# A change to a kernel

A Trainium2 kernel in raw Bass. Each change is traced through the code before it is run; then its result is given, and at the end why.

## The inputs

From the reference program:

~~~python
D_MODEL = 1024
BATCH = 1
SEQ = 256
DEPTH = 2
GRID_W = 64
CTX_LEN = 256
N_EVEN = (DEPTH + 1) // 2
N_ODD = DEPTH // 2
EPS = 1e-6
ROPE_HEAD_DIM = 64
ROPE_FREQS = ROPE_HEAD_DIM // 4
ROPE_BASE = 10000.0
SC_WIDTH = D_MODEL // 2
DA_HEADS = 4
DA_HEAD_DIM = ROPE_HEAD_DIM
DA_V_DIM = 2 * DA_HEAD_DIM
DA_QK_WIDTH = DA_HEADS * 2 * DA_HEAD_DIM
DA_WIDTH = DA_HEADS * DA_V_DIM
Q_BLOCK = 128
EVEN_SPLITS = (SC_WIDTH, 2 * SC_WIDTH, 3 * SC_WIDTH, 3 * SC_WIDTH + DA_QK_WIDTH, 3 * SC_WIDTH + 2 * DA_QK_WIDTH)
EVEN_IN = 3 * SC_WIDTH + 2 * DA_QK_WIDTH + DA_WIDTH
EVEN_OUT = SC_WIDTH + DA_WIDTH
POOL_WINDOWS = (2, 4, 8, 16)
POOL_RADII = tuple(w // 2 for w in POOL_WINDOWS)
POOL_GROUPS = 4
POOL_WIDTH = D_MODEL // 2
POOL_GROUP_DIM = POOL_WIDTH // POOL_GROUPS
RET_HEADS = 4
RET_QK_DIM = ROPE_HEAD_DIM
RET_V_DIM = 2 * RET_QK_DIM
RET_QK_WIDTH = RET_HEADS * RET_QK_DIM
RET_WIDTH = RET_HEADS * RET_V_DIM
RET_CHUNK = 128
ODD_OUT = POOL_WIDTH + RET_WIDTH
TOP_K = 4
def setup_inputs(seed=0):
    out = dict(first_inputs(seed))
    for name, value in second_inputs(seed + 1).items():
        if name != "x":
            out[name + "_2"] = value
    return out
def setup_inputs(seed=0):
    import zlib
    import numpy as np
    out = dict(_drawn_inputs(seed))
    spreads = {}
    factors = {'da_q_norm': 5.52,
     'da_k_norm': 4.811,
     'da_lq1': 7.666,
     'da_lk1': 8.0,
     'da_lq2': 6.449,
     'da_lk2': 8.0,
     'da_subln_g': 2.728,
     'pool_scale': 3.641,
     'ret_gn_g': 6.269,
     'ffn_conv_b': 8.0,
     'g_post_mix_2': 2.937,
     'attn_norm_w_2': 2.945,
     'hgrn_lb_2': 3.703,
     'hgrn_norm_w_2': 6.402,
     'g_post_ffn_2': 4.393,
     'b_router_2': 4.231,
     'b_gu_2': 8.0,
     'b_down_2': 8.0}
    for name, (base, spread) in spreads.items():
        noise = np.random.default_rng([zlib.crc32(name.encode()), seed]).standard_normal(out[name].shape)
        drawn = base * np.exp(spread * noise) if base else spread * noise
        out[name] = __import__('jax').numpy.asarray(drawn.astype(out[name].dtype))
    for name, factor in factors.items():
        out[name] = (out[name] * factor).astype(out[name].dtype)
    return out
~~~

## The kernel

This version passes the check below. Parts that the changes do not touch are left out, as marked.

~~~python
from contextlib import ExitStack
import numpy as np
import concourse.bass as bass
from concourse import mybir
ALU = mybir.AluOpType
ACT = mybir.ActivationFunctionType
AX = mybir.AxisListType
F32 = mybir.dt.float32
I32 = mybir.dt.int32
P = 128
D = 1024
DC = D // P
S = 256
T2 = 512
# ... lines 15 to 20 left out
MAXB = S * 4 // CAP + NE
# ... lines 22 to 25 left out
GUC = 8
# ... lines 27 to 83 left out
def program(nc, xin, vec, tab, late, brouter, mod_w, ev_w_in, ev_w_out, od_w_in, od_w_out, pool_w,
            ffn_w_up, ffn_w_down, w_ada, w_in2, w_out2, w_router, w_gu, w_down, out):
    with ExitStack() as ctx:
        def sb(name, shape, dt=F32):
            return ctx.enter_context(nc.sbuf_tensor(name, shape, dt))
        def sem(name):
            return ctx.enter_context(nc.semaphore(name))
        wring = sb("wring", [P, RING, SLOT])
        xT = sb("xT", [P, DC, T2])
        hT = sb("hT", [P, DC, T2])
        big = sb("big", [P, 24, T2])
        tmp = sb("tmp", [P, 6, T2])
        vecs = sb("vecs", [P, NV])
        tabs = sb("tabs", [P, NT])
        modv = sb("modv", [P, 3, 48, 2])
        gsc = sb("gsc", [P, 6, DC, 2])
        cs = sb("cs", [P, DC, 32])
        sel = sb("sel", [P, 64])
        sm = sb("sm", [P, 128])
        brow = sb("brow", [1, NE])
        rows = sb("rows", [P, 2, 256])
        topi = sb("topi", [P, 8], mybir.dt.uint32)
        wr = sb("wr", [P, DC, NE])
        routes = rows.rearrange("p a b -> p (a b)")[:, 0:2 * (MAXB + 1) + 2 * NE + 1].bitcast(I32)
# ... lines 108 to 111 left out
        bank = [ctx.enter_context(nc.psum_tensor(f"bank{i}", [P, 512], F32)) for i in range(8)]
        def V(name, a=0, b=None):
            at, n = VOFF[name]
            return vecs[:, at + a:at + (n if b is None else b)]
        def V1(name, i=0):
            return V(name, i, i + 1)
# ... lines 118 to 123 stand in the diff
        lncnt, invc = [[late_row(i) for i in r] for r in (range(2, 4), range(4, 8))]
        def Qh(h):
            return big[:, h, :]
        def Kh(h):
            return big[:, 4 + h, :]
        def Vt(tt):
# ... lines 130 to 134 left out
        bank_full = [sem(f"bank_full{i}") for i in range(8)]
# ... lines 136 to 139 left out
        def G(name):
            if name not in names:
                names[name] = sem(name)
            return names[name]
        turn = {}
# ... lines 145 to 149 left out
        ring_use = [[0, -1] for _ in range(RING)]
        def place():
            i = min(range(ring_now[0]), key=lambda i: ring_use[i][1])
# ... lines 153 to 156 left out
        def full(eng, key):
            b, n = turn[key]
            eng.wait_ge(bank_full[b], n + 1)
            return bank[b]
        def freed(eng, key):
            b, n = turn[key]
            eng.wait_ge(bank_free[b], n + 1)
        def release(ins, key):
            ins.then_inc(bank_free[turn[key][0]], 1)
        block = ctx.enter_context(nc.Block())
        def colsrc(w, c0, n=256, k0=0, k1=8):
            return (w[128 * k0:128 * k1, c0:c0 + n].rearrange("(k p) n -> p k n", p=P), (k1 - k0) * n)
# ... lines 169 to 242 left out
        extra, light, blocks, past, lights, key, scratch, before, fewer = [
# ... lines 244 to 264 left out
        def pair_banks(i, half):
            return [bank[4 * (i % 2) + x][:, 0:half] for x in range(4)]
        PAIR_SLOT = {}
        SUMMED = [(0, 5)] + [(1, part) for part in range(5)] + [(2, 1), (2, 2)]
        at_half = [wring[:, NARROW + i // 2, D * (i % 2):D * (i % 2) + D] for i in range(10)]
        MODW = at_half[0:3]
        LATEW, LATE_SUM = [wring[:, 9, 0:D], wring[:, 9, D:], wring[:, 10, 0:D]], [wring[:, 11, 0:D], wring[:, 11, D:]]
# ... lines 272 to 285 left out
        def _(pe):
            pending = [0]
            def mm(o, l, r, start, stop, inc=None):
                ins = pe.matmul(o, l, r, start=start, stop=stop, skip_group_check=True)
                if inc is not None:
                    ins.then_inc(inc, 1)
                elif pending[0]:
                    ins.then_inc(w_used, 1)
                    pending[0] -= 1
                return ins
            def claim(key, b=None):
                if b is None:
                    b = ringbank[0] % 4
                    ringbank[0] += 1
                turn[key] = (b, turns[b])
                if turns[b]:
                    pe.wait_ge(bank_free[b], turns[b])
                turns[b] += 1
                return bank[b], bank_full[b]
            def slot(src):
                stream.append(src)
                i, uses = place()
                pe.wait_ge(w_full[i], 16 * (uses + 1))
                return wring[:, i, :]
            def done():
                pending[0] += 1
            def stat(key, mat, srcs, waits):
                bk, fl = claim(key)
                for i, s in enumerate(srcs):
                    waits(i)
                    last = i == len(srcs) - 1
                    mm(bk[:, 0:s.shape[-1]], mat, s, i == 0, last, fl if last else None)
            def norm(n):
                T = NORM[n][2]
                if n in SUMS_FIRST:
                    def squares(i):
                        if i == 0:
                            pe.wait_ge(G("squares_summed"), 5 * (SUMS_FIRST.index(n) + 1))
                        else:
# ... lines 325 to 331 stand in the diff
                if n in IN_NORM:
                    modulation(*IN_NORM[n])
                if n == 1:
                    turn_rows(0, 5)
            seen = [0]
            def hwait(n, c):
                if DC * n + c + 1 > seen[0]:
                    seen[0] = DC * n + c + 1
                    if c % 2 == 0:
                        pe.wait_ge(G("h_even"), 4 * n + c // 2 + 1)
                    elif c % 4 == 1:
                        pe.wait_ge(G("h_pool"), 2 * n + c // 4 + 1)
                    else:
                        pe.wait_ge(G("h_own"), 2 * n + c // 4 + 1)
            def modulation(m, part):
                w = (mod_w[0], mod_w[1], w_ada[0])[m].rearrange("(p t) n -> p t n", t=8)
                bk, fl = claim(("mr", m, part), 7)
                for s in range(4):
                    ws = slot((w[:, 2 * s:2 * s + 2, D * part:D * part + D], 2048)).rearrange("p (k n) -> p k n", k=2)
                    for k in range(2):
                        t = 2 * s + k
                        for g in range(4):
# ... lines 354 to 359 stand in the diff
                if i == 0:
                    pe.wait_ge(G("sel_set"), 1)
                pe.wait_ge(G("mod_acc"), summed[8 * i + 8])
                bk, fl = claim(("mr", m, part), 4 + part % 2)
                for x, acc in enumerate(ws):
                    last = x == len(ws) - 1
                    w = 2 if m == 2 else x
                    for g in range(4):
                        mm(bk[32 * g:32 * g + 32, 0:256], sel[:, 32 - w:64 - w], acc[:, 256 * g:256 * g + 256],
                           x == 0, last, fl if last and g == 3 else None)
            def turn_rows(m, part):
                freed(pe, ("mr", m, part))
                bk, fl = claim(("mod", m, part), 6 if m == 0 or (m == 1 and part % 2 == 0) else 7)
                for i in range(2):
                    ins = pe.transpose(bk[:, P * i:P * i + P], rows[:, part % 2, P * i:P * i + P], ident)
                ins.then_inc(fl, 1)
            def project(keys, src, n, T, wait=True, first=0, tok0=0):
                ws = slot(src).rearrange("p (k n) -> p k n", k=8)
                for cc, key in enumerate(keys):
                    bk, fl = claim(key)
                    for k in range(DC):
                        if wait:
                            hwait(n, k)
                        mm(bk[:, 0:T], ws[:, k, P * cc:P * cc + P], hT[:, k, tok0:tok0 + T],
                           k == 0, k == DC - 1, fl if k == DC - 1 else None)
                done()
            def project_rows(tag, w, c0, n, tiles, cols=range(2)):
                for s in cols:
                    ws = slot(colsrc(w, c0 + 256 * s)).rearrange("p (k n) -> p k n", k=8)
                    for tt in tiles:
                        bk, fl = claim((tag, s, tt))
                        for k in range(DC):
                            hwait(n, k)
                            mm(bk[:, 0:256], hT[:, k, P * tt:P * tt + P], ws[:, k, :],
                               k == 0, k == DC - 1, fl if k == DC - 1 else None)
                    done()
            def contract(tag, w, srcs, T, waits, behind=None, between=None):
                ng = (len(srcs) + 7) // 8
                for pair in range(4):
                    b2 = [claim((tag, 2 * pair + cc)) for cc in range(2)]
                    for g in range(ng):
                        k0, k1 = 8 * g, min(8 * g + 8, len(srcs))
                        ws = slot(colsrc(w, 256 * pair, 256, k0, k1)).rearrange("p (k n) -> p k n", n=256)
                        for cc in range(2):
                            for k in range(k0, k1):
# ... lines 405 to 407 left out
                                mm(b2[cc][0][:, 0:T], ws[:, k - k0, P * cc:P * cc + P], srcs[k],
# ... lines 409 to 411 left out
                        done()
                    if between:
                        between(pair)
            def ffn_seven(l, T):
# ... lines 416 to 435 left out
                for i in range(NPAIR):
# ... lines 437 to 442 left out
                    own[i] = slot(colsrc(ffn_w_up[l], FFN * (i % 2) + 256 * (i // 2))).rearrange("p (k n) -> p k n", k=8)
# ... lines 444 to 446 left out
                    if i == 0:
                        for k in range(4):
                            hwait(n, k)
# ... lines 450 to 452 left out
                    if i == 0:
                        for k in range(4, 8):
                            hwait(n, k)
# ... lines 456 to 470 left out
                def between(pair):
                    if pair == 0:
                        turn_rows(*IN_NORM[n])
# ... lines 474 to 478 left out
                    if pair == 1:
                        turn_rows(1, 0)
                        reduce(1, 1)
                        reduce(1, 2)
                    if pair == 2:
                        turn_rows(1, 1)
                        turn_rows(1, 2)
                        reduce(1, 3)
                        reduce(1, 4)
                def between_late(pair):
                    if pair == 1:
                        reduce(2, 1)
                    if pair == 2:
                        turn_rows(2, 1)
                        reduce(2, 2)
                    if pair == 3:
                        turn_rows(2, 2)
                pe.wait_ge(G(f"st_out{l}"), NPAIR - 1)
                pe.wait_ge(G(f"st_c11{l}"), NPAIR - 1)
                contract(("dn", l), ffn_w_down[l], [big[:, j, 0:T] for j in range(FC)], T,
                         lambda j: pe.wait_ge(G(f"st_act{l}"), j + 1), late, between)
                ring_now[0] = RING
# ... lines 501 to 513 stand in the diff
            win = ev_w_in[0]
            def qk_stat(c):
                freed(pe, ("qk", c))
                stat(("qks", c), bd64, [tmp[:, c % 2, :]], lambda i: None)
            def qk_rot(c):
# ... lines 519 to 538 stand in the diff
                k0 = 0 if qt < 2 else S
                for m in range(2):
                    bk, fl = claim(("s", u, m), 4 + m)
                    mm(bk[:, 0:T2 - k0], Qh(h)[64 * m:64 * m + 64, P * qt:P * qt + P],
                       Kh(h)[64 * m:64 * m + 64, k0:T2], True, True, fl)
            def turn_p(u):
# ... lines 545 to 547 left out
                bk, fl = claim(("pt", u), 6)
                for i in range(nk):
                    ins = pe.transpose(bk[:, P * i:P * i + P], tmp[:, 2 * (u % 2), P * i:P * i + P], ident)
                ins.then_inc(fl, 1)
            def pv(u):
# ... lines 553 to 555 left out
                bk, fl = claim(("o", u))
                for i in range(nk):
                    mm(bk[:, 0:P], Vt(4 - nk + i)[:, P * h:P * h + P], tmp[:, 4 + u % 2, P * i:P * i + P],
                       i == 0, i == nk - 1, fl if i == nk - 1 else None)
            def fill(u, held):
                ws = held.rearrange("p (k n) -> p k n", k=8)
                if u < 4:
                    bk, fl = claim(("v0", 1, u))
                    for k in range(DC):
                        mm(bk[:, 0:256], hT[:, k, P * u:P * u + P], ws[:, k, :], k == 0, k == DC - 1,
                           fl if k == DC - 1 else None)
                else:
                    part, j = FILL[u]
                    bk, fl = claim(("g", part, j))
                    for k in range(DC):
                        mm(bk[:, :], ws[:, k, P * (j % 2):P * (j % 2) + P], hT[:, k, :], k == 0, k == DC - 1,
                           fl if k == DC - 1 else None)
            for u in range(len(UNITS) + 2):
                if u < len(UNITS):
                    scores(u)
                    if u == 0:
                        held = slot(colsrc(win, 2560 + 256))
                    elif u >= 4 and u % 2 == 0:
                        part, j = FILL[u]
                        held = slot(colsrc(win, 512 * part + P * j))
                    fill(u, held)
                    if u == 3 or (u >= 4 and u % 2):
                        done()
# ... lines 584 to 587 left out
            for h in range(4):
                stat(("os", h), ones, [hT[:, h, :]], lambda i: pe.wait_ge(G("o_squared"), h + 1))
# ... lines 590 to 595 left out
            turn_rows(1, 3)
            turn_rows(1, 4)
            norm(2)
            win = od_w_in[0]
# ... lines 600 to 603 left out
            for i in range(4):
                key = ("rk", i) if i < 2 else ("rq", i - 2)
# ... lines 606 to 642 left out
            ws = slot((pool_w[0].rearrange("g c d -> c g d"), 512))
# ... lines 644 to 655 left out
            win = w_in2[0]
# ... lines 657 to 776 left out
            for k in range(DC):
                s = k % 4
                hwait(5, k)
# ... lines 780 to 846 left out
            def gate_up(ts, e, first=None):
                for t in ts:
                    ws = wslot(t, e)
# ... lines 850 to 858 left out
            def down(e, n, ss=range(4)):
                for s in ss:
                    if s < 2:
                        pe.wait_ge(G("m_ac"), 2 * n + s - 1)
                    ws = wslot(GUC + s, e).rearrange("p (j n) -> p j n", j=2)
# ... lines 864 to 922 left out
            with pe.Fori(1, nblk) as b:
# ... lines 924 to 927 left out
                flip(bank[7], SGS.rearrange("p t s -> p (t s)"), 2, G("m_gt"))
# ... lines 929 to 944 left out
            flip(bank[7], SGS.rearrange("p t s -> p (t s)"), 2, G("m_gt"))
# ... lines 946 to 949 left out
            for n, c in enumerate((0, 1, 2, 3, 6, 7, 4, 5)):
# ... lines 951 to 954 left out
                mm(bank[4][:, 0:S], ones, hT[:, c, 0:S], n == 0, n == DC - 1, G("fin_stat") if n == DC - 1 else None)
        @block.scalar
        def _(act):
# ... lines 958 to 962 left out
            def A(o, i, f, **kw):
                return act.activation(o, i, f, **kw)
            def rstd(key, o, n, width):
                bk = full(act, key)
                r = A(o, bk[:, 0:width], ACT.Ln, scale=1.0 / n, bias=C("eps"))
                release(r, key)
                freed(act, key)
                return A(o, o, ACT.Exp, scale=-0.5)
            def logs():
                act.preload_act_table_set("natural_log_exp_and_others")
            def norm_root(n, ready):
                m, part, T = NORM[n]
                if n in (0, 2, 4):
                    logs()
# ... lines 977 to 987 stand in the diff
                                scale=gsc[:, n, c, hf:hf + 1], bias=modv[:, m, 8 * part + c, hf:hf + 1])
                    ins.then_inc(G("h_even"), 1)
                if n in IN_NORM:
                    take_rows(*IN_NORM[n])
            def norm(n, ready):
                norm_root(n, ready)
                if n == 1:
                    take_rows(0, 5)
                norm_affine(n)
            def ffn_seven(l, T):
                half = T // 2
                for i in range(NPAIR + 1):
                    if i < NPAIR:
# ... lines 1001 to 1003 left out
                        A(PART[i % 2][0][:, 0:half], pair_banks(i, half)[0], ACT.Copy).then_inc(G(f"st_p1{l}"), 1)
# ... lines 1005 to 1014 left out
                    if i < NPAIR:
# ... lines 1016 to 1021 left out
                        A(COUT[i % 2][:, 0, 0:half], pair_banks(i, half)[0], ACT.Copy).then_inc(G(f"st_c11{l}"), 1)
# ... lines 1023 to 1026 left out
            in_rows = {}
            def take_rows(m, part):
                bk = full(act, ("mr", m, part))
                if part % 2 in in_rows:
                    full(act, in_rows[part % 2])
                in_rows[part % 2] = ("mod", m, part)
                release(A(rows[:, part % 2, :], bk[:, 0:256], ACT.Copy), ("mr", m, part))
            act.dma_start(vecs[:, 0:VLATE], vec[:, 0:VLATE]).then_inc(G("vecs_in"), 16)
            act.dma_start(tabs[:, 0:TLATE], tab[:, 0:TLATE]).then_inc(G("tabs_in"), 16)
            act.wait_ge(G("vecs_in"), 16)
# ... lines 1037 to 1052 stand in the diff
                rstd(("qks", c), tmp[:, 2 + c % 2, :], 64, T2).then_inc(G("qk_rstd"), 1)
            for c in range(8):
                bk = full(act, ("qk", c))
                if c >= 2:
                    full(act, ("qks", c - 2))
                A(big[:, c, :], bk[:, :], ACT.Copy)
                release(A(tmp[:, c % 2, :], bk[:, :], ACT.Square), ("qk", c))
# ... lines 1060 to 1067 stand in the diff
            act.dma_start(vecs[:, VLATE:], vec[:, VLATE:]).then_inc(G("late_params"), 16)
            act.dma_start(tabs[:, TLATE:], tab[:, TLATE:]).then_inc(G("late_params"), 16)
            for tt in range(4):
                take_v(0, tt)
            def exps(u):
                h, qt = UNITS[u]
# ... lines 1074 to 1077 left out
                for m in range(2):
                    bk = full(act, ("s", u, m))
                    release(A(tmp[:, 2 * (u % 2) + m, 0:w], bk[:, 0:w], ACT.Exp, scale=0.125,
                              bias=sm[:, 8 + 8 * (u % 2) + m:9 + 8 * (u % 2) + m],
                              accum_out=sm[:, 10 + 8 * (u % 2) + m:11 + 8 * (u % 2) + m]), ("s", u, m))
            def copy_pt(u):
# ... lines 1084 to 1088 left out
                release(A(tmp[:, 4 + u % 2, 0:w], bk[:, 0:w], ACT.Copy), ("pt", u))
            def copy_o(u):
                h, qt = UNITS[u]
                bk = full(act, ("o", u))
                release(A(Oh(h)[:, P * qt:P * qt + P], bk[:, 0:P], ACT.Copy), ("o", u))
            def copy_c(j):
                bk = full(act, ("g", 1, j))
                release(A(big[:, 20 + j, :], bk[:, :], ACT.Copy), ("g", 1, j))
# ... lines 1097 to 1109 left out
            for h in range(4):
                A(hT[:, h, :], Oh(h), ACT.Square).then_inc(G("o_squared"), 1)
# ... lines 1112 to 1116 left out
            for part in range(5):
                take_rows(1, part)
# ... lines 1119 to 1121 left out
            link(A(sm[:, 24:32], vecs[:, VOFF["decf"][0]:VOFF["decf"][0] + 8], ACT.Exp))
            link(A(sm[:, 24:32], sm[:, 24:32], ACT.Copy, scale=-1.0))
            def decay(h):
# ... lines 1125 to 1129 left out
                A(EXPB, DISTB, ACT.Exp, scale=sm[:, 28 + h:29 + h]).then_inc(G("decays"), 1)
# ... lines 1131 to 1164 left out
            A(sm[:, 32:36], sm[:, 32:36], ACT.Sigmoid).then_inc(G("lb"), 1)
# ... lines 1166 to 1184 left out
            for h in range(4):
# ... lines 1186 to 1189 left out
                A(CAT2[4 + h], CAT2[4 + h], ACT.Exp, scale=-1.0).then_inc(G("exp_b"), 1)
# ... lines 1191 to 1264 left out
            rstd("post", tmp[:, 0, 0:S], D, S).then_inc(G("post_rstd"), 1)
# ... lines 1266 to 1278 left out
            for tt in range(2):
                act.wait_ge(G("neg_top"), tt + 1)
                A(rt[:, 32 * tt:32 * tt + 32], lg[:, tt, :], ACT.Exp, bias=sm[:, 104 + tt:105 + tt]).then_inc(G("gate_exp"), 1)
            take_h2(1)
            def take_rows_x(n):
                act.wait_ge(G("m_rows"), n)
                A(XS, bank[7][:, :], ACT.Copy).then_inc(G("m_rows_out"), 1)
            def take_columns(n):
                act.wait_ge(G("m_xn"), n - 2)
                act.wait_ge(G("m_lin"), n - 1)
                A(XG, XN, ACT.Copy).then_inc(G("m_xg"), 1)
# ... lines 1290 to 1292 left out
            def take_act(n):
                for hf in range(2):
                    act.wait_ge(G("m_at"), 2 * n + hf - 1)
                    A(AC[:, S * hf:S * hf + S], bank[6 + hf][:, S * hf:S * hf + S], ACT.Copy).then_inc(G("m_ac"), 1)
            def take_g(n):
                act.wait_ge(G("m_gt"), n)
                A(SGT, bank[7][:, 0:S], ACT.Copy).then_inc(G("m_sgt"), 1)
            take_rows_x(1)
            bk = full(act, "gt")
            release(A(GT, bk[:, 0:S], ACT.Copy), "gt")
# ... lines 1303 to 1315 left out
            for c in range(6):
                A(hT[:, c, 0:S], bank[c // 2][:, S * (c % 2):S * (c % 2) + S], ACT.Square).then_inc(G("fin_sq_act"), 1)
            act.wait_ge(G("fin_stat"), 1)
            link(A(tmp[:, 0, 0:S], bank[4][:, 0:S], ACT.Ln, scale=1.0 / D, bias=C("eps")))
            A(tmp[:, 0, 0:S], tmp[:, 0, 0:S], ACT.Exp, scale=-0.5).then_inc(G("fin_rstd"), 1)
        @block.vector
        def _(dve):
# ... lines 1323 to 1328 left out
            def TT(o, a, b, op):
                return v.tensor_tensor(o, a, b, op)
            def TS(o, a, s1, s2, op0, op1=None):
                return v.tensor_scalar(o, a, s1, s2, op0, op1) if op1 is not None else v.tensor_scalar(o, a, s1, None, op0)
            def STT(o, a, s1, b, op0, op1):
                return v.scalar_tensor_tensor(o, a, s1, b, op0, op1)
            MUL, ADD, SUB = ALU.mult, ALU.add, ALU.subtract
            def modulation(m, part):
                w = 2 if m < 2 else 1
                key = ("mod", m, part)
                bk = full(dve, key)
                mv = modv[:, m, 8 * part:8 * part + 8, :].rearrange("p (g i) w -> p g i w", i=2)
                bs = V(f"mod_b{m}", 8 * part, 8 * part + 8).rearrange("p (g i) -> p g i", i=2)
                tr = bk[:, 0:256].rearrange("p (i g w) -> p g i w", i=2, g=4)
                for x in range(w):
                    ins = TT(mv[:, :, :, x], tr[:, :, :, 2 if m == 2 else x], bs, ADD)
                release(ins, key)
                if part % 3 == 1:
                    freed(dve, key)
                    gain = (("n1_0", "n2_0"), ("n1_1", "n2_1"), ("gpm", "gpf"))[m][part // 3]
                    STT(gsc[:, 2 * m + part // 3, :, 0:w], modv[:, m, 8 * part:8 * part + 8, 0:w], 1.0,
                        V(gain).unsqueeze(2).to_broadcast([P, DC, w]), ADD, MUL).then_inc(G("gsc"), 1)
            def norm(n):
                T = NORM[n][2]
                dve.wait_ge(G("rstd"), n + 1)
                for c in range(DC):
                    TT(hT[:, c, 0:T], xT[:, c, 0:T], tmp[:, 0, 0:T], MUL).then_inc(G("x_scaled"), 1)
                    if n and c % 4 == 3:
# ... lines 1357 to 1363 stand in the diff
                    ins = TS(h, h, gsc[:, n, c, hf:hf + 1], modv[:, m, 8 * part + c, hf:hf + 1], MUL, ADD)
                ins.then_inc(G("h_own"), 1)
            def residual(tag, m, part, T):
                for c in range(DC):
                    bk = full(dve, (tag, c))
                    for hf in range(T // S):
                        ins = STT(xT[:, c, S * hf:S * hf + S], bk[:, S * hf:S * hf + S],
                                  modv[:, m, 8 * part + c, hf:hf + 1], xT[:, c, S * hf:S * hf + S], MUL, ADD)
# ... lines 1372 to 1374 left out
            def accumulate(m, part, ts=range(8)):
                i = SUMMED.index((m, part))
                for t in ts:
                    n = 8 * i + t
                    dve.wait_ge(G(f"modw_in{n % 3}"), 16 * (n // 3 + 1))
                    for x, acc in enumerate(ACC[i]):
                        w = 2 if m == 2 else x
                        if t:
                            dve.wait_ge(G("mod_acc"), summed[n - 1] + x + 1)
                            ins = STT(acc, mod_tile(n), cs[:, t, w:w + 1], acc, MUL, ADD)
                        else:
                            ins = TS(acc, mod_tile(n), cs[:, t, w:w + 1], None, MUL)
                        ins.then_inc(G("mod_acc"), 1)
            def residual_pair(tag, m, part, pair, T):
                for c in (2 * pair, 2 * pair + 1):
                    bk = full(dve, (tag, c))
                    for hf in range(T // S):
                        ins = STT(xT[:, c, S * hf:S * hf + S], bk[:, S * hf:S * hf + S],
                                  modv[:, m, 8 * part + c, hf:hf + 1], xT[:, c, S * hf:S * hf + S], MUL, ADD)
                    release(ins, (tag, c))
            def weight_sums(l, i):
                at, uses, last = places[PAIR_SLOT[l, i]]
                ws = wring[:, at, :].rearrange("p (k n) -> p k n", k=8)
                b11, b12, b21, b22 = ws[:, 0:4, 0:P], ws[:, 0:4, P:], ws[:, 4:8, 0:P], ws[:, 4:8, P:]
# ... lines 1399 to 1406 left out
            def ffn_seven(l, T):
                n, half = 1 + 2 * l, T // 2
                def hidden_sums():
                    for k in range(4):
# ... lines 1411 to 1414 left out
                        link(TT(HSUM[0][:, k, 0:half], hT[:, k, half:T], hT[:, 4 + k, half:T], ADD))
                        ins = TT(HSUM[1][:, k, 0:half], HSUM[0][:, k, 0:half], hT[:, k, 0:half], SUB)
                    ins.then_inc(G(f"st_hsum{l}"), 1)
                    TT(HSUM[2][:, :, 0:half], hT[:, 0:4, 0:half], hT[:, 0:4, half:T], SUB).then_inc(G(f"st_hsum{l}"), 1)
                    dve.wait_ge(G(f"st_hsum{l}"), 1)
                    TT(HSUM[3][:, :, 0:half], hT[:, 4:8, 0:half], HSUM[1][:, :, 0:half], SUB).then_inc(G(f"st_hsum{l}"), 1)
# ... lines 1421 to 1436 left out
                def convolve(jj):
                    for c in range(2):
# ... lines 1439 to 1441 left out
                        link(STT(t[:, :, 1:S], co[:, :, 0:S - 1], V1(f"fcw_{l}", j), t[:, :, 1:S], MUL, ADD))
                        ins = STT(t[:, :, 0:S - 1], co[:, :, 1:S], V1(f"fcw_{l}", 2 * FC + j), t[:, :, 0:S - 1], MUL, ADD)
# ... lines 1444 to 1454 left out
                if l == 0:
                    modulation(0, 5)
# ... lines 1457 to 1470 left out
            def down_first():
# ... lines 1472 to 1474 left out
                modulation(*IN_NORM[1])
# ... lines 1476 to 1478 left out
                modulation(1, 0)
                accumulate(1, 4)
                residual_pair(("dn", 0), 0, 5, 2, T2)
                modulation(1, 1)
                modulation(1, 2)
                residual_pair(("dn", 0), 0, 5, 3, T2)
                modulation(1, 3)
                modulation(1, 4)
            def down_second():
                accumulate(2, 1)
                residual_pair(("dn", 1), 1, 5, 0, S)
                modulation(*IN_NORM[3])
                accumulate(2, 2)
                residual_pair(("dn", 1), 1, 5, 1, S)
                residual_pair(("dn", 1), 1, 5, 2, S)
                modulation(2, 1)
# ... lines 1495 to 1500 stand in the diff
            TT(sm[0:64, 0:1], V("lq1")[0:64], V("lk1")[0:64], MUL)
# ... lines 1502 to 1512 stand in the diff
                dve.wait_ge(G("qk_rstd"), c + 1)
                STT(big[:, c, :], big[:, c, :], V("qg") if c < 4 else V("kg"), tmp[:, 2 + c % 2, :],
                    MUL, MUL).then_inc(G("qk_norm"), 1)
            def turn_pairs(x, t, key):
                bk = full(dve, key)
                release(TT(t, bk[:, 0:S], C("sin"), MUL), key)
                link(TT(x, x, C("cos"), MUL))
                return TT(x, x, t, ADD)
            for c2 in range(5):
                if c2 < 4:
                    qk_norm(2 * c2)
                    qk_norm(2 * c2 + 1)
# ... lines 1525 to 1532 stand in the diff
                o = 8 + 8 * (u % 2)
                for m in range(2):
                    bk = full(dve, ("s", u, m))
                    ins = v.tensor_reduce(sm[:, o + 6 + m:o + 7 + m], bk[:, 0:w], AX.X, ALU.max)
                link(ins)
                TS(sm[:, o:o + 2], sm[:, o + 6:o + 8], -0.125, None, MUL).then_inc(G("att_max"), 1)
            def att_p(u):
# ... lines 1540 to 1545 left out
                link(v.reciprocal(sm[:, o + 4:o + 6], sm[:, o + 2:o + 4]))
                link(TS(e1, e1, sm[:, o + 5:o + 6], sm[:, 4:5], MUL, MUL))
                STT(e0, e0, sm[:, o + 4:o + 5], e1, MUL, SUB).then_inc(G("att_p"), 1)
            def conv_gates(part, j):
                cx, y = big[:, 20 + j, :], Yc(j)
                if part == 2:
# ... lines 1552 to 1557 left out
                    link(STT(yy[:, :, 1:S], cc[:, :, 0:S - 1], V1("scw", j), yy[:, :, 1:S], MUL, ADD))
                    link(STT(yy[:, :, 0:S - 1], cc[:, :, 1:S], V1("scw", 8 + j), yy[:, :, 0:S - 1], MUL, ADD))
# ... lines 1560 to 1562 left out
            dve.wait_ge(G("lam"), 1)
# ... lines 1564 to 1570 left out
            for h in range(4):
                dve.wait_ge(G("o_rstd"), h + 1)
                link(STT(Oh(h), Oh(h), V("subln"), tmp[:, h, :], MUL, MUL))
# ... lines 1574 to 1619 left out
                link(v.tensor_tensor_scan(cs_, C("ones"), RCAT[g], 0.0, MUL, ADD))
# ... lines 1621 to 1649 left out
            TS(sm[:, 36:40], sm[:, 32:36], -1.0, 1.0, MUL, ADD).then_inc(G("lb_rest"), 1)
            norm(4)
            dve.wait_ge(G("lb_rest"), 1)
            for h in range(4):
                freed(dve, ("frg", h))
                TS(KD[h], KE[h], sm[:, 36 + h:37 + h], sm[:, 32 + h:33 + h], MUL, ADD).then_inc(G("forget"), 1)
# ... lines 1656 to 1666 left out
            def gates(h):
# ... lines 1668 to 1672 left out
                TS(sm[:, 120:121], sm[:, 32:33], 1.0, None, MUL).then_inc(G("g_ready"), 1)
# ... lines 1674 to 1686 left out
            def a_p(u):
# ... lines 1688 to 1693 left out
                TT(t, t, st[:, 0:n].unsqueeze(2).to_broadcast([P, n, w]), MUL).then_inc(G("a_p"), 1)
            def hgrn_states(h):
# ... lines 1696 to 1714 left out
                TS(sm[:, 121:122], sm[:, 32:33], 1.0, None, MUL).then_inc(G("states"), 1)
# ... lines 1716 to 1736 left out
            TT(pgain, V("gqm"), modv[:, 2, 16:24, 0], MUL).then_inc(G("pgain"), 1)
# ... lines 1738 to 1753 left out
            for tt in range(2):
# ... lines 1755 to 1768 left out
                TS(sm[:, 122:123], sm[:, 32:33], 1.0, None, MUL).then_inc(G("neg_top"), 1)
# ... lines 1770 to 1795 left out
            v.tensor_tensor_scan(past, C("ones", 0, NE), extra, 0.0, MUL, ADD)
            link(TS(blocks, extra, 1.0, None, ADD))
            link(v.tensor_tensor_scan(lights, C("ones", 0, NE), light, 0.0, MUL, ADD))
# ... lines 1799 to 1806 left out
            link(v.tensor_tensor_reduce(out=scratch[mine, :], in0=key[mine, :], in1=C("ident", 0, NE)[mine, :], scale=1.0,
                                        scalar=0.0, op0=MUL, op1=ADD, accum_out=key_own))
            link(v.tensor_tensor_reduce(out=scratch[mine, :], in0=blocks[mine, :], in1=C("ident", 0, NE)[mine, :],
                                        scale=1.0, scalar=0.0, op0=MUL, op1=ADD, accum_out=blocks_own))
# ... lines 1811 to 1826 left out
            TS(sm[:, 126:127], sm[:, 32:33], 1.0, None, MUL).then_inc(G("routed"), 1)
            dve.wait_ge(G("m_x"), 1)
            v.tensor_copy(XG, bank[7][:, :]).then_inc(G("m_xg"), 1)
# ... lines 1830 to 1833 left out
            TS(sm[:, 124:125], sm[:, 32:33], 1.0, None, MUL).then_inc(G("tables"), 1)
# ... lines 1835 to 1841 left out
            TS(sm[:, 125:126], sm[:, 32:33], 1.0, None, MUL).then_inc(G("gates"), 1)
# ... lines 1843 to 1847 left out
            def one_hot(e):
                one = C("fold").rearrange("p (l e) -> p l e", l=2)[:, :, bass.ds(e, 1)]
                v.tensor_copy(OH, one.to_broadcast([P, 2, CAP])).then_inc(G("m_oh"), 1)
# ... lines 1851 to 1859 left out
            def take_x(n):
                dve.wait_ge(G("m_x"), n)
                v.tensor_copy(XG, bank[7][:, :]).then_inc(G("m_xg"), 1)
            def activate(n, e):
                dve.wait_ge(G("m_glu"), n)
                TS(GL, bank[4][:, :], 7.0, None, ALU.min).then_inc(G("m_glu_in"), 1)
                one_hot(e)
                dve.wait_ge(G("m_lin"), n)
                TS(LI, bank[5][:, :], 7.0, -7.0, ALU.min, ALU.max).then_inc(G("m_lin_in"), 1)
                dve.wait_ge(G("m_glu_in"), n)
                dve.wait_ge(G("m_lin_in"), n)
                STT(LI, LI, 1.0, GL, ADD, MUL).then_inc(G("m_prod"), 1)
# ... lines 1872 to 1874 left out
            def take_ids(n, held):
# ... lines 1876 to 1878 left out
                v.tensor_copy(ITOK[0:1, :], bank[7][0:1, 0:CAP]).then_inc(G("m_tok"), 1)
            def take_y(n):
                dve.wait_ge(G("m_y"), n)
                v.tensor_copy(YK, bank[6][:, :]).then_inc(G("m_yk"), 1)
# ... lines 1883 to 1902 left out
            fgain = sm[:, 112:120]
            TT(fgain, V("gqf"), modv[:, 2, 40:48, 0], MUL)
# ... lines 1905 to 1908 left out
            link(v.tensor_copy(big[:, 19, :], bank[3][:, :]))
            y = big[:, 19, :].rearrange("p (c s) -> p c s", s=S)
            TT(hT[:, 6:8, 0:S], y, y, MUL).then_inc(G("fin_sq_dve"), 1)
            dve.wait_ge(G("fin_rstd"), 1)
            for c in range(DC):
                ins = STT(YF[c], bank[c // 2][:, S * (c % 2):S * (c % 2) + S], fgain[:, c:c + 1], tmp[:, 0, 0:S], MUL, MUL)
# ... lines 1915 to 1920 left out
        def _(pool):
            def sum_squares(n):
                T, base = NORM[n][2], 5 * SUMS_FIRST.index(n)
                for c in range(1, 6):
                    pool.wait_ge(G("x_squared"), DC * n + c + 1)
                    if c > 1:
                        pool.wait_ge(G("squares_summed"), base + c - 1)
                    pool.tensor_tensor(hT[:, 0, 0:T], hT[:, 0, 0:T], hT[:, c, 0:T], ALU.add).then_inc(
# ... lines 1929 to 1936 stand in the diff
                                                 gsc[:, n, c, hf:hf + 1], modv[:, m, 8 * part + c, hf:hf + 1],
                                                 ALU.mult, ALU.add)
                    ins.then_inc(G("h_pool"), 1)
            for n in range(len(NORM)):
                if n in SUMS_FIRST:
                    sum_squares(n)
                norm_affine(n)
            source = hT.rearrange("p (i c) t -> p i c t", i=2)
# ... lines 1945 to 1947 left out
            with pool.Fori(1, nblk) as b:
# ... lines 1949 to 1951 left out
                for g in range(CAP // 16):
                    _, toks = nc.values_load_multi_w_load_instructions(
# ... lines 1954 to 1963 left out
        def _(sp):
# ... lines 1965 to 1981 left out
            def load_mod(n):
# ... lines 1983 to 1994 left out
                w = (mod_w[0], mod_w[1], w_ada[0])[m].rearrange("(p t) n -> p t n", t=8)
                sp.dma_start(mod_tile(n), w[:, t, D * part:D * part + D]).then_inc(G(f"modw_in{n % 3}"), 16)
# ... lines 1997 to 2013 left out
            with sp.Fori(1, NE) as turn:
                done = sp.value_load(ends[0:1, bass.ds(turn - 1, 1)], min_val=0, max_val=MAXB - 2)
                e = sp.value_load(turn_of[0:1, bass.ds(turn, 1)], min_val=0, max_val=NE - 1)
                for s in range(RING):
                    sp.wait_ge(G("moe_used"), done * RING + (s + 1))
# ... lines 2019 to 2068 left out
~~~

## The check

Each version is built for the chip and then run in the instruction-level simulator with its race detector on. The run must end, and the outputs must be finite and agree with the reference within bounds. A version can fail by a data race, a semaphore race, a deadlock, NaN or inf, wrong values, a read of memory that it has not written, or a refusal by the build. The simulator fills memory that was never written with NaN and refuses most reads of bytes that still belong to an earlier tile. The race detector takes semaphore waits and drains, with what follows from them, as order. Queue order serves between TensorE's matmuls and transposes, except in the row-tile case below; on another engine it does not order a compute instruction's write after an earlier compute instruction's read, whatever the distance. It also counts as data races, when nothing orders them, two engines on one PSUM bank and 32-partition quadrant, reads included; two matmuls from different row tiles of one tiling mode into one bank and quadrant; and two Pool instructions in which different Q7 cores both read or both write the same 16 partitions, the cores being counted from each operand's start partition. A wait on an engine's compute instruction covers its earlier compute instructions. Most reads of SBUF or PSUM bytes last written under another tensor's name are refused, padding included.

## Change 1, to the kernel above

~~~diff
--- before.py
+++ after.py
@@ -118,6 +118,7 @@
         def C(name, a=0, b=None):
             at, n = TOFF[name]
             return tabs[:, at + a:at + (n if b is None else b)]
+        first_ones = tmp[:, 5, 0:P]
         ident, ones, bd64, rotm = C("ident"), C("ones", 0, P), C("bd64"), C("rot")
         def late_row(i):
             return xT[:, i, S:T2]
@@ -325,7 +326,9 @@
                             pe.wait_ge(G("x_squared"), DC * n + 6 + i)
                     stat(("stat", n), ones, [hT[:, c, 0:T] for c in (0, 6, 7)], squares)
                 else:
-                    stat(("stat", n), ones, [hT[:, c, 0:T] for c in range(DC)],
+                    if n == 0:
+                        pe.wait_ge(G("ones_set"), 1)
+                    stat(("stat", n), ones if n else first_ones, [hT[:, c, 0:T] for c in range(DC)],
                          lambda c: pe.wait_ge(G("x_squared"), DC * n + c + 1))
                 if n == 1:
                     reduce(0, 5)
@@ -354,6 +357,26 @@
                             mm(bk[32 * g:32 * g + 32, 0:256], cs[:, t, :], ws[:, k, 256 * g:256 * g + 256],
                                t == 0, t == 7, fl if t == 7 and g == 3 else None)
                     done()
+            def modulation_half(h, give_back):
+                w = mod_w[0].rearrange("(p t) n -> p t n", t=8)
+                bk, fl = claim(("mh", h), 7)
+                for a in range(2):
+                    ws = [slot((w[:, 4 * a:4 * a + 4, D * q + T2 * h:D * q + T2 * h + T2], 2048)).rearrange(
+                        "p (k n) -> p k n", k=4) for q in range(2)]
+                    for k in range(4):
+                        t = 4 * a + k
+                        for g in range(4):
+                            mm(bk[32 * g:32 * g + 32, 0:256], cs[:, t, :], ws[g // 2][:, k, 256 * (g % 2):256 * (g % 2) + 256],
+                               t == 0, t == 7, fl if t == 7 and g == 3 else None)
+                    if give_back:
+                        done()
+                        done()
+            def turn_half(h):
+                freed(pe, ("mh", h))
+                bk, fl = claim(("modh", h), 6)
+                for i in range(2):
+                    ins = pe.transpose(bk[:, P * i:P * i + P], rows[:, h, P * i:P * i + P], ident)
+                ins.then_inc(fl, 1)
             def reduce(m, part):
                 i = SUMMED.index((m, part))
                 ws = ACC[i]
@@ -501,13 +524,11 @@
                 PAIR_SLOT["back", l] = len(places) - 1
                 for i in range(NARROW, RING):
                     ring_use[i][1] = PAIR_SLOT["back", l]
-            pe.wait_ge(G("tabs_in"), 16)
             norm(0)
             pe.wait_ge(G("cond"), 1)
-            modulation(0, 0)
-            turn_rows(0, 0)
-            modulation(0, 1)
-            turn_rows(0, 1)
+            modulation_half(0, True)
+            pe.wait_ge(G("tabs_in"), 16)
+            turn_half(0)
             bk, fl = claim("lam")
             pe.wait_ge(G("lam_prod"), 1)
             mm(bk[:, 0:2], ones[0:64, :], sm[0:64, 0:2], True, True, fl)
@@ -519,20 +540,47 @@
                 pe.wait_ge(G("qk_norm"), c + 1)
                 bk, fl = claim(("rot", c), 4 + c % 2)
                 mm(bk[:, 0:S], rotm, big[:, c, 0:S], True, True, fl)
-            for c2 in range(4):
+            def project_part(ws, k0, c):
+                bk, fl = bank[turn["qk", c][0]], bank_full[turn["qk", c][0]]
+                for k in range(k0, k0 + 4):
+                    hwait(0, k)
+                    mm(bk[:, :], ws[:, k - k0, P * c:P * c + P], hT[:, k, :], k == 0, k == DC - 1,
+                       fl if k == DC - 1 else None)
+            ws = slot(colsrc(win, 1536, T2, 0, 4)).rearrange("p (k n) -> p k n", k=4)
+            for c in range(3):
+                claim(("qk", c))
+                project_part(ws, 0, c)
+            modulation_half(1, False)
+            claim(("qk", 3))
+            project_part(ws, 0, 3)
+            for _ in range(5):
+                done()
+            turn_half(1)
+            ws = slot(colsrc(win, 1536, T2, 4, 8)).rearrange("p (k n) -> p k n", k=4)
+            project_part(ws, 4, 0)
+            project_part(ws, 4, 1)
+            qk_stat(0)
+            project_part(ws, 4, 2)
+            qk_stat(1)
+            project_part(ws, 4, 3)
+            done()
+            modulation(0, 2)
+            qk_rot(0)
+            qk_rot(1)
+            qk_stat(2)
+            qk_stat(3)
+            for c2 in (2, 3):
                 project([("qk", 2 * c2), ("qk", 2 * c2 + 1)], colsrc(win, 1536 + 256 * c2), 0, T2)
-                if c2:
-                    qk_rot(2 * c2 - 2)
-                    qk_rot(2 * c2 - 1)
+                qk_rot(2 * c2 - 2)
+                qk_rot(2 * c2 - 1)
                 qk_stat(2 * c2)
                 qk_stat(2 * c2 + 1)
-                if c2:
-                    turn_rows(0, 1 + c2)
-                if c2 < 3:
-                    modulation(0, 2 + c2)
+                turn_rows(0, c2)
+                modulation(0, 1 + c2)
             project_rows("v0", win, 2560, 0, range(4), (0,))
             qk_rot(6)
             qk_rot(7)
+            turn_rows(0, 4)
             def scores(u):
                 h, qt = UNITS[u]
                 pe.wait_ge(G("qk_rope"), 4 + h + 1)
@@ -977,11 +1025,20 @@
                 for c in range(DC):
                     ready(c)
                     A(hT[:, c, 0:T], xT[:, c, 0:T], ACT.Square).then_inc(G("x_squared"), 1)
+                if n == 0:
+                    act.wait_ge(G("tabs_in"), 16)
                 rstd(("stat", n), tmp[:, 0, 0:T], D, T).then_inc(G("rstd"), 1)
             def norm_affine(n):
                 m, part, T = NORM[n]
-                act.wait_ge(G("gsc"), n + 1)
+                if n:
+                    act.wait_ge(G("gsc"), n + 2)
                 for c in range(0, DC, 2):
+                    if n == 0 and c % 4 == 0:
+                        if c:
+                            bk = full(act, "lam")
+                            release(A(sm[:, 2:4], bk[:, 0:2], ACT.Exp), "lam")
+                        take_half(c // 4)
+                        act.wait_ge(G("gsc"), 1 + c // 4)
                     act.wait_ge(G("x_scaled"), DC * n + c + 1)
                     for hf in range(T // S):
                         ins = A(hT[:, c, S * hf:S * hf + S], hT[:, c, S * hf:S * hf + S], ACT.Identity,
@@ -1037,16 +1094,15 @@
             act.wait_ge(G("cs_zero"), 1)
             A(cs[:, :, 0:2], V("cin").rearrange("p (t w) -> p t w", w=2), ACT.Silu)
             A(cs[:, :, 2], V("c2"), ACT.Silu).then_inc(G("cond"), 1)
-            act.wait_ge(G("tabs_in"), 16)
+            def take_half(h):
+                bk = full(act, ("mh", h))
+                in_rows[h] = ("modh", h)
+                release(A(rows[:, h, :], bk[:, 0:256], ACT.Copy), ("mh", h))
             act.wait_ge(G("x_loaded"), 16)
             norm_root(0, lambda c: None)
-            take_rows(0, 0)
-            take_rows(0, 1)
             norm_affine(0)
             act.dma_start(wr[:, :, :], w_router[0].rearrange("(k p) e -> p k e", p=P)).then_inc(G("router_in"), 16)
             act.dma_start(brow[:, :], brouter).then_inc(G("router_in"), 16)
-            bk = full(act, "lam")
-            release(A(sm[:, 2:4], bk[:, 0:2], ACT.Exp), "lam")
             def qk_rstd(c):
                 if c >= 2:
                     act.wait_ge(G("qk_norm"), c - 1)
@@ -1060,8 +1116,8 @@
                 if c % 2:
                     qk_rstd(c - 1)
                     qk_rstd(c)
-                    if c < 7:
-                        take_rows(0, 2 + c // 2)
+                    if c > 1:
+                        take_rows(0, 1 + c // 2)
             def take_v(s, tt):
                 bk = full(act, ("v0", s, tt))
                 release(A(Vt(tt)[:, 256 * s:256 * s + 256], bk[:, 0:256], ACT.Copy), ("v0", s, tt))
@@ -1357,7 +1413,7 @@
                         norm_affine(n, c)
             def norm_affine(n, c):
                 m, part, T = NORM[n]
-                dve.wait_ge(G("gsc"), n + 1)
+                dve.wait_ge(G("gsc"), n + 2 if n else 1 + c // 4)
                 dve.wait_ge(G("x_scaled"), DC * n + c + 1)
                 for hf in range(T // S):
                     h = hT[:, c, S * hf:S * hf + S]
@@ -1495,6 +1551,7 @@
                 residual_pair(("dn", 1), 1, 5, 3, S)
                 modulation(2, 2)
             v.memset(cs[:, :, :], 0.0).then_inc(G("cs_zero"), 1)
+            v.memset(first_ones, 1.0).then_inc(G("ones_set"), 1)
             link(v.memset(sel[:, :], 0.0))
             v.memset(sel[:, 32:33], 1.0).then_inc(G("sel_set"), 1)
             dve.wait_ge(G("vecs_in"), 16)
@@ -1502,11 +1559,23 @@
             TT(sm[0:64, 1:2], V("lq2")[0:64], V("lk2")[0:64], MUL).then_inc(G("lam_prod"), 1)
             TT(sm[:, 32:36], V("hlb", 0, 4), V("hlb", 4, 8), SUB).then_inc(G("lb_diff"), 1)
             dve.wait_ge(G("tabs_in"), 16)
+            def modulation_half(h):
+                key = ("modh", h)
+                bk = full(dve, key)
+                mv = modv[:, 0, 0:16, :].rearrange("p (q h g i) w -> p q h g i w", q=2, h=2, g=2)
+                bs = V("mod_b0", 0, 16).rearrange("p (q h g i) -> p q h g i", q=2, h=2, g=2)
+                tr = bk[:, 0:256].rearrange("p (i q g w) -> p q g i w", i=2, q=2, g=2)
+                for q in range(2):
+                    for x in range(2):
+                        ins = TT(mv[:, q, h, :, :, x], tr[:, q, :, :, x], bs[:, q, h], ADD)
+                release(ins, key)
+                freed(dve, key)
+                STT(gsc[:, 0, 4 * h:4 * h + 4, 0:2], modv[:, 0, 8 + 4 * h:12 + 4 * h, 0:2], 1.0,
+                    V("n1_0", 4 * h, 4 * h + 4).unsqueeze(2).to_broadcast([P, 4, 2]), ADD, MUL).then_inc(G("gsc"), 1)
+                norm_affine(0, 4 * h + 3)
             norm(0)
-            modulation(0, 0)
-            modulation(0, 1)
-            norm_affine(0, 3)
-            norm_affine(0, 7)
+            modulation_half(0)
+            modulation_half(1)
             freed(dve, "lam")
             TS(sm[:, 4:5], sm[:, 2:3], sm[:, 3:4], LAM0, SUB, ADD).then_inc(G("lam"), 1)
             def qk_norm(c):
@@ -1525,8 +1594,8 @@
                 if c2:
                     for c in (2 * c2 - 2, 2 * c2 - 1):
                         turn_pairs(big[:, c, 0:S], tmp[:, 4 + c % 2, 0:S], ("rot", c)).then_inc(G("qk_rope"), 1)
-                    if c2 < 4:
-                        modulation(0, 1 + c2)
+                    if c2 > 1:
+                        modulation(0, c2)
             def att_max(u):
                 h, qt = UNITS[u]
                 w = T2 if qt < 2 else S
@@ -1929,8 +1998,8 @@
                         G("squares_summed"), 1)
             def norm_affine(n):
                 m, part, T = NORM[n]
-                pool.wait_ge(G("gsc"), n + 1)
                 for c in (1, 5):
+                    pool.wait_ge(G("gsc"), n + 2 if n else 1 + c // 4)
                     pool.wait_ge(G("x_scaled"), DC * n + c + 1)
                     for hf in range(T // S):
                         ins = pool.tensor_scalar(hT[:, c, S * hf:S * hf + S], hT[:, c, S * hf:S * hf + S],
~~~

### Trace

1. Hunks in order:
- `first_ones = tmp[:, 5, 0:P]`, an alias.
- PE norm 0 stat uses it after `ones_set`.
- PE gains `modulation_half` (bank 7) and `turn_half` (bank 6, `rows[:, h]`).
- PE start: the `tabs_in` wait moves after `modulation_half(0, True)`.
- PE projection: chunks 0 to 3 use two half-K slots of [128, 4, 512]; `modulation_half(1)` sits between; `turn_rows` and `modulation` shift.
- ACT: `tabs_in` wait before `rstd`, `gsc` at n + 2, lam and `take_half` inside `norm_affine(0)`, `take_rows(0, 1 + c // 2)`.
- DVE: `gsc` counts, memset of ones, `modulation_half`, `modulation(0, c2)`.
- Pool: `gsc` counts per c.

2. Does anything overwrite `first_ones` too early? DVE's memset increments `ones_set` once, and PE waits for 1 before the stat. The next printed writer of tmp row 5 is `turn_pairs(... tmp[:, 4 + c % 2, 0:S] ...)` at c = 1. DVE has by then passed `dve.wait_ge(G("rstd"), n + 1)`, which ACT raises only after `full` on the stat bank. That orders the write after the PE read.

3. Who needs tabs earlier than the moved waits? ACT's first tab read is `C("eps")` in `rstd`, directly behind the new wait. The Silu and Square calls name no table. PE's `ident` in `turn_half(0)` and `ones` in lam follow the PE wait, and `modulation_half(0)` reads only `cs` (behind `cond`) and the ring.

4. Column arithmetic. Quadrant g takes `ws[g // 2]`, columns 256*(g%2), so matrix column = 1024q + 512h + 256g' + j, with q = g // 2 and g' = g % 2. After two transposes, bank 6 column 128i + 32(2q + g') + w holds j = 128i + p. The chunk is 4h + 2g' + i of part q. `tr` is "(i q g w)" and `mv` splits 16 as (q h g i), index 8q + 4h + 2g' + i; both agree, as does `bs`. The gain takes modv 8 + 4h to 12 + 4h, which is part 1, and n1_0 4h to 4h + 4. Each TT has one PSUM input and [P, 2, 2] operands, legal for VectorE.

5. Accumulation in bank 7: t = 4a + k runs 0 to 7, start at 0, full at t = 7, g = 3. Each quadrant has one group, so a start's clear of the bank and quadrant (the Trainium skill, "PSUM — Partial Sum Buffer") meets no other open group.

6. Ring. Stream items: 0-3 mh0, 4 Q half, 5-8 mh1, 9 Q half, 10-13 mod 2, 14 project, 15-18, 19, 20-23. The total of 24 matches before (8 + 4*1 + 12). Each new item is 4*512 = 2048 elements, one slot. mh0 calls done four times; the a = 1 matmuls carry two increments and `project_part(ws, 0, 0)` carries the other two, so w_used is 4. Items 4-8 are held together and are given back by five `done()` after chunk 3. Could that starve the ring? Slots 9 to 11 exist and `at_half` spans five, so NARROW is at least 5; the exact initial `ring_now` is left out. If 7, item 7 needs item 0 back, 8 needs 1 and 9 needs 2: all within w_used 4. The first matmuls of `project_part(ws, 4, 0)` lift it to 9. Item 4 is not marked free before its last read by chunk 3.

7. Ring banks: stat 0, lam 1, qk0 2, qk1 3, qk2 0, qk3 1. qk2 needs stat released, which ACT's rstd does. qk3 needs lam released; ACT does that at c = 4, before `take_half(1)`. PE issues mh1 before claiming qk3 and has issued lam earlier, so ACT's `full("lam")` is met.

8. First-half cycle hunt. PE chunk 0, k = 0..3 needs h_even 1 and 2, h_pool 1, h_own 1. ACT c = 0 takes mh0, releases bank 7 (count 1), waits gsc 1. PE `turn_half(0)` precedes the projection, so DVE gets modh0, increments gsc to 1 and raises h_own 1 by `norm_affine(0, 3)`. Pool c = 1 waits gsc 1 and x_scaled 2; DVE has made all eight x_scaled already. Nothing here needs mh1.

9. Second half. mh1 claims bank 7 with bank_free 1, met. ACT c = 4: lam, take mh1 into rows 1, wait gsc 2. PE goes on through chunk 3 (k below 4 only) to `turn_half(1)`, bank 6 free 1 from DVE. DVE adds gsc 2 and `norm_affine(0, 7)`. `project_part(ws, 4, 0)` then meets h_even 3, h_pool 2, h_own 2. ACT c = 2 and 6 need no fresh gsc wait, since their half's wait at c = 0 or 4 stands in front. No cycle.

10. Squares in tmp rows 0 and 1: ACT c = 2 waits `full(("qks", 0))` before rewriting row 0. PE sends `qk_stat(0)` without any need of ACT c = 2. qks0..3 land in banks 2, 3, 0, 1, each claim gated by release of qk0..3. `qk_rot(0)` and `qk_rot(1)` need qk_norm 1 and 2; ACT made rstd 0 and 1 at c = 1, and DVE norms them at c2 = 0.

11. Middle trip. ACT c = 3 ends with `take_rows(0, 2)`: full bank 7 turn 2, issued by PE before the rots; it first waits `("modh", 0)` full, so the transposes of rows 0 are done before the overwrite. PE c2 = 2: qk4 in bank 2 needs two frees, met; rot 2 needs DVE to free bank 4 at `turn_pairs` of 0, which follows qk_norm 2 and 3 whose stats are already issued. Then `turn_rows(0, 2)` claims bank 6 with 2 frees (both halves) and DVE's c2 = 2 `modulation(0, 2)` consumes it.

12. Last trip. PE c2 = 3 turns part 3 (bank 6, 3 frees) and sums part 4. ACT c = 7 takes part 4 after waiting on ("mod", 0, 2), the last reader of rows 0. `turn_rows(0, 4)` needs 4 frees on bank 6, the fourth from DVE c2 = 3. DVE c2 = 4 needs rots 6 and 7, issued just before that turn. Parts 2, 3 and 4 are each produced and consumed once.

13. Later `gsc` counts: two for norm 0, then (0,4), (1,1), (1,4), (2,1), (2,4) give 3 to 7, which n + 2 matches for n = 1 to 5 on ACT, DVE and Pool. Uses of `gsc` in left-out lines cannot be checked.

14. Hazard after moving lam: `sm[:, 2:4]` is still read behind `freed(dve, "lam")`. DVE reaches that after both halves, and ACT's release at c = 4 waits on nothing later from DVE. DVE's own STT of `gsc` waits through `freed(dve, key)` on its last TT, which covers the earlier ones.

15. Weighing: no printed line yields a race, a cycle or a wrong index. The riskiest new access is the five-slot hold around `modulation_half(1, False)`, closed by the five `done()` after `project_part(ws, 0, 3)` and w_used 4 beforehand. What remains is the unseen ring and SP loader. The forecast is a pass.

Verdict before the run: it passes the check (chance of passing: 86 in 100).

### Result

The version passed the check. It also gave the right result on a Trainium2 chip.

## Why change 1 passed

A near version deadlocked:

~~~text
DeadlockException: Deadlock detected!
simulate(): machine quiescent with 26 timeline(s) still parked — deadlock:
  Core 0: DVE waits for PE, PE waits for DVE.
  The program has branches, so an instruction said to be still to come may never run.
  Core 0: DVE is stuck at I-6103 (TensorTensor, kernel.py:1385): bank_full6 (Sem106) is 1 and must be >= 2. PE I-175 (Matmult, kernel.py:378) would add 1, but comes 6 instructions after I-168, where PE i
~~~

From that version to this one:

~~~diff
--- before.py
+++ after.py
@@ -1035,4 +1035,7 @@
                 for c in range(0, DC, 2):
                     if n == 0 and c % 4 == 0:
+                        if c:
+                            bk = full(act, "lam")
+                            release(A(sm[:, 2:4], bk[:, 0:2], ACT.Exp), "lam")
                         take_half(c // 4)
                         act.wait_ge(G("gsc"), 1 + c // 4)
@@ -1101,6 +1104,4 @@
             act.dma_start(wr[:, :, :], w_router[0].rearrange("(k p) e -> p k e", p=P)).then_inc(G("router_in"), 16)
             act.dma_start(brow[:, :], brouter).then_inc(G("router_in"), 16)
-            bk = full(act, "lam")
-            release(A(sm[:, 2:4], bk[:, 0:2], ACT.Exp), "lam")
             def qk_rstd(c):
                 if c >= 2:
~~~

Ring banks go out in order: stat 0, "lam" 1, then ("qk", 0) to ("qk", 3) on 2, 3, 0, 1. So `claim(("qk", 3))` must wait for the release of "lam", and PE reaches `turn_half(1)` only after that claim. ACT makes the release. In this version it stands under `if c:` inside `norm_affine(0)`, ahead of `take_half(c // 4)` and of the wait for `gsc` 2.

The near version put the release after all of `norm_affine(0)`. ACT then waits for `gsc` 2 at c = 4. DVE must give it in `modulation_half(1)`, which needs the second fill of bank 6. PE makes that fill in `turn_half(1)`, behind the claim that waits for ACT.

The message shows DVE's part: `bank_full6` is 1 and must be >= 2, and PE's I-175 comes 6 instructions after I-168. The text breaks off there, so that I-168 is held by bank 1's free count is likely, not printed. The message names only DVE and PE; by the code the circle passes through ACT. The deciding rule comes from the code: a bank's next claim waits for its last release. The chip run of this version is reported correct; no chip run of the near version is shown.

The trace in hindsight. The forecast was right. Step 7 decided it: "ACT does that at c = 4, before `take_half(1)`", the very edge the near version lacked. Step 15 ranked the five-slot hold as riskiest and passed over this one.

Step 6, "The first matmuls of `project_part(ws, 4, 0)` lift it to 9": false. Its k = 7 matmul carries `fl`, so three increments take `w_used` from 4 to 7; 9 comes in `project_part(ws, 4, 1)`. Step 6, "so NARROW is at least 5": does not follow; `at_half` only requires NARROW + 5 <= RING. Step 9 lists "h_even 3" but chunk 0 also needs 4, at k = 6; ACT's c = 6 supplies it.

Step 6 rested on the left-out ring size and loader, and step 13 left other `gsc` uses open; the pass settles both for this build.

To carry over. When a change puts work between a bank's earlier use and its next claim, find the engine that releases the bank and check that nothing it waits for first lies behind that claim on the claiming engine.
